# A change to a kernel

A Trainium2 kernel in raw Bass. Each change is traced through the code before it is run; then its result is given, and at the end why.

## The inputs

From the reference program:

~~~python
D_MODEL = 1024
BATCH = 1
SEQ = 2048
DEPTH = 1
DEC_BATCH = 1
DEC_SEQ = 32
PAST_LEN = 512
CHUNK = 64
MIX_WIDTH = D_MODEL
POOL_WIDTH = MIX_WIDTH // 2
POOL_WINDOWS = (2, 4, 8, 16)
POOL_GROUPS = len(POOL_WINDOWS)
POOL_GROUP_WIDTH = POOL_WIDTH // POOL_GROUPS
POOL_HIST = max(POOL_WINDOWS) - 1
SB_WIDTH = MIX_WIDTH - POOL_WIDTH
SB_HEAD_DIM = 64
SB_HEADS = SB_WIDTH // SB_HEAD_DIM
SB_SCALE = 1.0 / math.sqrt(SB_HEAD_DIM)
QBLOCK = 128
D_FF = int(math.ceil(8 * D_MODEL / 3 / 256)) * 256
DEEPNORM_ALPHA = (2 * DEPTH) ** 0.25
DEEPNORM_BETA = (8 * DEPTH) ** -0.25
LN_EPS = 1e-5
kernel_name = "pool_stickbreak_hybrid_stream_step"
_drawn_inputs = setup_inputs
def setup_inputs(seed: int = 0) -> dict:
    key = jax.random.key(seed)
    kk = jax.random.split(key, 20)
    f32 = jnp.float32
    nrm = lambda k, shape: jax.random.normal(k, shape, f32)
    v_col = jnp.concatenate([jnp.ones((POOL_WIDTH + 2 * SB_WIDTH,), f32),
                             jnp.full((SB_WIDTH,), DEEPNORM_BETA, f32)])
    return {
        "x_prompt": nrm(kk[0], (BATCH, SEQ, D_MODEL)),
        "x_sample": nrm(kk[1], (DEC_BATCH, DEC_SEQ, D_MODEL)),
        "cache_k": nrm(kk[2], (DEPTH, DEC_BATCH, PAST_LEN, SB_HEADS, SB_HEAD_DIM)),
        "cache_v": DEEPNORM_BETA * nrm(kk[3], (DEPTH, DEC_BATCH, PAST_LEN, SB_HEADS, SB_HEAD_DIM)),
        "state_pool": nrm(kk[4], (DEPTH, DEC_BATCH, POOL_HIST, POOL_WIDTH)),
        "c_prompt": nrm(kk[5], (BATCH, D_MODEL)),
        "c_sample": nrm(kk[6], (DEC_BATCH, D_MODEL)),
        "w_ada": 0.5 * D_MODEL ** -0.5 * nrm(kk[7], (DEPTH, D_MODEL, 6 * D_MODEL)),
        "b_ada": 0.02 * nrm(kk[8], (DEPTH, 6 * D_MODEL)),
        "w_in": D_MODEL ** -0.5 * nrm(kk[9], (DEPTH, D_MODEL, POOL_WIDTH + 3 * SB_WIDTH)) * v_col,
        "w_pool": POOL_GROUP_WIDTH ** -0.5 * nrm(kk[10], (DEPTH, POOL_GROUPS, POOL_GROUP_WIDTH, POOL_GROUP_WIDTH)),
        "pool_scale": 1.0 + 0.1 * nrm(kk[11], (DEPTH, POOL_WIDTH)),
        "w_o": DEEPNORM_BETA * MIX_WIDTH ** -0.5 * nrm(kk[12], (DEPTH, MIX_WIDTH, D_MODEL)),
        "ln1_g": 1.0 + 0.02 * nrm(kk[13], (DEPTH, D_MODEL)),
        "ln1_b": 0.02 * nrm(kk[14], (DEPTH, D_MODEL)),
        "w_gu": D_MODEL ** -0.5 * nrm(kk[15], (DEPTH, D_MODEL, 2 * D_FF)),
        "w_down": DEEPNORM_BETA * D_FF ** -0.5 * nrm(kk[16], (DEPTH, D_FF, D_MODEL)),
        "ln2_g": 1.0 + 0.02 * nrm(kk[17], (DEPTH, D_MODEL)),
        "ln2_b": 0.02 * nrm(kk[18], (DEPTH, D_MODEL)),
    }
def setup_inputs(seed=0):
    import zlib
    import numpy as np
    out = dict(_drawn_inputs(seed))
    spreads = {}
    factors = {'cache_k': 8.0,
     'cache_v': 7.297,
     'state_pool': 4.718,
     'pool_scale': 5.304,
     'ln1_g': 20.531,
     'ln1_b': 21.55,
     'ln2_g': 23.292,
     'ln2_b': 23.719,
     'w_gu': 3.612,
     'w_down': 3.615}
    for name, (base, spread) in spreads.items():
        noise = np.random.default_rng([zlib.crc32(name.encode()), seed]).standard_normal(out[name].shape)
        drawn = base * np.exp(spread * noise) if base else spread * noise
        out[name] = __import__('jax').numpy.asarray(drawn.astype(out[name].dtype))
    for name, factor in factors.items():
        out[name] = (out[name] * factor).astype(out[name].dtype)
    return out
~~~

## The kernel

This version passes the check below. Parts that the changes do not touch are left out, as marked.

~~~python
import concourse.bass as bass
from concourse import mybir
from contextlib import ExitStack
f32 = mybir.dt.float32
f16 = mybir.dt.float16
bf16 = mybir.dt.bfloat16
i32 = mybir.dt.int32
ALU = mybir.AluOpType
ACT = mybir.ActivationFunctionType
AX = mybir.AxisListType
RMAX = bass.bass_isa.ReduceOp.max
P = 128
D = 1024
KD = D // P
SEQ = 2048
NT = SEQ // P
TS = 32
# ... lines 18 to 26 left out
NF = FF // P
# ... lines 28 to 35 left out
def encoder_step(nc, x_prompt, x_sample, cache_k, cache_v, state_pool, c_prompt, c_sample,
                 w_ada, b_ada, w_in, w_pool, pool_scale, w_o, ln1_g, ln1_b,
                 w_gu, w_down, ln2_g, ln2_b,
                 y_prompt, y_sample, new_k_prompt, new_v_prompt, new_pool_prompt,
                 new_k_sample, new_v_sample, new_pool_sample):
    ctx = ExitStack()
    with ctx:
        def sb(name, shape, dt):
            return ctx.enter_context(nc.sbuf_tensor(name, shape, dt))
        def sem(name):
            return ctx.enter_context(nc.semaphore(name))
        q_s_dram = nc.dram_tensor("q_s_dram", (NPAIR, P, TS), f32).ap()
        k_s_dram = nc.dram_tensor("k_s_dram", (NPAIR, P, TS), f32).ap()
        q_hl_dram = nc.dram_tensor("q_hl_dram", (NPAIR, 2, P, SEQ), f16).ap()
        k_hl_dram = nc.dram_tensor("k_hl_dram", (NPAIR, 2, P, SEQ), f16).ap()
# ... lines 51 to 56 stand in the diff
        ln2_rows = sb("ln2_rows", [P, 2, D], f32)
        mod_t = sb("mod_t", [P, 6, KD, 2], f32)
        col = sb("col", [P, 88], f32)
        small = sb("small", [P, 112], f32)
        wmax = sb("wmax", [P, 40], f32)
        ones_r = sb("ones_r", [8, P], f32)
        cond_t = sb("cond_t", [P, KD, TS], f32)
        fold = sb("fold", [P, TS], f32)
        hidden_t = sb("hidden_t", [P, KD, 2, TOK], f16)
        WORK = 33400
        work = sb("work", [P, WORK], f32)
        ps = ctx.enter_context(nc.psum_tensor("ps", [P, 8, 512], f32))
        def w32(at, n):
            assert at + n <= WORK, (at, n)
            return work[:, at:at + n]
        def w16(at, n):
            assert at + n // 2 <= WORK, (at, n)
            return work[:, at:at + n // 2].bitcast(f16)
# ... lines 75 to 91 left out
        A_X = [w32(1024 * i, 1024) for i in range(6)] + [w32(22528, 1024), w32(23552, 1024)]
# ... lines 93 to 123 left out
        C_V = [w32(22576 + D * e, D).rearrange("p (i c) -> p i c", c=HD) for e in range(2)]
# ... lines 125 to 146 left out
        D_X1 = [w32(10240, 1024), w32(11264, 1024)]
        D_XH = [w32(12288, 1024), w32(13312, 1024)]
        D_HF = [w32(14352, 1024), w32(15376, 1024)]
        D_STAT = [w32(22544, 16), w32(22560, 16)]
        E_HID = w16(0, NF * 2 * 768).rearrange("p (j h t) -> p j h t", j=NF, h=2)
        E_X1 = [w32(16896 + 1024 * i, 1024) for i in range(3)]
        E_G2 = w32(19968, 2048).rearrange("p (b n) -> p b n", b=2)
        E_H = w32(22016, 384)
        E_STAT = [w32(22400 + 16 * i, 16) for i in range(3)]
        E_GRAW = [w32(22576, 2048), w32(16896, 2048)]
        E_GHL = [w16(24624 + 2048 * s, 4096).rearrange("p (h w k n) -> p h w k n", h=2, w=2, k=KD) for s in range(2)]
        E_TSUM = [w32(at, 512) for at in (30768, 31280, 18944, 19456)]
        E_THL = w16(28720, 4096).rearrange("p (q h n) -> p q h n", q=4, h=2)
        E_GS = [w16(24624 + 3584 * s, 7168).rearrange("p (q h k n) -> p q h k n", q=7, h=2, k=4) for s in range(2)]
        E_C1, E_C2, E_C3 = [w32(22016, 384), w32(31792, 384)], w32(32176, 384), w32(32560, 384)
# ... lines 162 to 175 stand in the diff
        mod_max, mod_ar, mod_set = sem("mod_max"), sem("mod_ar"), sem("mod_set")
        parts_copied, parts_sum = sem("parts_copied"), sem("parts_sum")
        dve = sem("dve_steps")
        pool_steps = sem("pool_steps")
        a_aggr, a_rstd, a_xhat = sem("a_aggr"), sem("a_rstd"), sem("a_xhat")
        a_tr, a_full, a_hi, a_lo = sem("a_tr"), sem("a_full"), sem("a_hi"), sem("a_lo")
        w_in_raw = [sem("w_in_raw0"), sem("w_in_raw1")]
        w_mx, w_ar, w_s, w_hi, w_lo = sem("w_mx"), sem("w_ar"), sem("w_s"), sem("w_hi"), sem("w_lo")
        proj_mm, proj_out = sem("proj_mm"), sem("proj_out")
        pooled_set, wpool_mm, wpool_out, rmax_set = sem("pooled_set"), sem("wpool_mm"), sem("wpool_out"), sem("rmax_set")
        pool_stored = sem("pool_stored")
        npool_mm, npool_out = sem("npool_mm"), sem("npool_out")
        q_stored = [sem("q_stored0"), sem("q_stored1")]
        k_stored = [sem("k_stored0"), sem("k_stored1")]
        t_hi, t_lo = sem("t_hi"), sem("t_lo")
# ... lines 191 to 218 left out
        gu_mm, sig_set, hid_set, hid_hi, hid_lo = sem("gu_mm"), sem("sig_set"), sem("hid_set"), sem("hid_hi"), sem("hid_lo")
        wd_raw = [sem(f"wd_raw{i}") for i in range(3)]
        wd_hi, wd_lo, dn_mm = sem("wd_hi"), sem("wd_lo"), sem("dn_mm")
        t_sum, tok_sum, c_set, add_set = sem("t_sum"), sem("tok_sum"), sem("c_set"), sem("add_set")
        gs_stored, gs_in = sem("gs_stored"), [sem("gs_in0"), sem("gs_in1")]
# ... lines 224 to 243 left out
        def tile_cols(t):
            return slice(t * P, t * P + P) if t < NT else slice(SEQ, TOK)
# ... lines 246 to 274 left out
        LN2_TILES = [*range(14), NT, *range(14, NT)]
        PASSES = [((0, 3), (1, 0), (2, 1)), ((3, 2), (4, 3), (5, 1)), ((6, 3), (7, 0), (8, 1)),
# ... lines 277 to 294 left out
        ALL_STORED = 64 * NF
        GS_STEPS = [(1, 0)] + [(q, j + (q == 1)) for j in range(NF) for q in (2, 6, 5, 7, 1, 4, 3)
                               if (q, j) != (1, NF - 1)]
        MM_AT = (2 * NF, 9 * NF, 16 * NF)
        GS_MM = {key: at + 1 for at, key in enumerate(GS_STEPS)}
        def product_n(grp, q, j):
            return MM_AT[grp - 1] + GS_MM[q, j]
        def copy_n(grp, c, j):
            return 3 * NF * (grp - 1) + 3 * j + c
        def add_n(grp, a, j):
            return 2 * NF * (grp - 1) + 2 * j + a
        def half_n(grp, half, j):
            return HID_AT[grp] + 2 * j + 2 - half
        def half_cols(grp, half):
            return E_BLKS[grp][half][0] - E_BLKS[grp][0][0]
        def half_width(grp):
            return E_BLKS[grp][0][1]
        def token_sum(q):
# ... lines 313 to 319 stand in the diff
            return ([(j, i) for j in range(whole) for i in range(len(PASSES[p]))] +
                    [(j, i) for i in range(len(PASSES[p])) for j in range(whole, NF)])
        DN_AT = {key: at + 1 for at, key in enumerate((p, j, i) for p in range(6) for j, i in down_steps(p))}
        def slab_used(g):
# ... lines 324 to 331 stand in the diff
        w_in_c = w_in[0].rearrange("(k p) (c n) -> c p k n", p=P, n=P)
        w_gu_c = w_gu[0].rearrange("(k p) (w j n) -> j w p k n", p=P, w=2, n=P)
        w_dn_c = w_down[0].rearrange("(j p) (c n) -> c p j n", p=P, n=P)
        nk_p = new_k_prompt[0, 0].rearrange("(i p) h d -> i p (h d)", p=P)
        nv_p = new_v_prompt[0, 0].rearrange("(i p) h d -> i p (h d)", p=P)
        nk_s = new_k_sample[0, 0].rearrange("t h d -> t (h d)")
        nv_s = new_v_sample[0, 0].rearrange("t h d -> t (h d)")
        flat_of = dict((
            ("g", w_gu[0].rearrange("a b -> (a b)").rearrange("(p n) -> p n", p=P)),
            ("d", w_down[0].rearrange("a b -> (a b)").rearrange("(p n) -> p n", p=P)),
            ("o", w_o[0].rearrange("a b -> (a b)").rearrange("(p n) -> p n", p=P))))
        MAXIMA = [("g", i) for i in range(22)] + [("d", i) for i in range(11)] + [("o", i) for i in range(4)] + [("v", 0)]
        MAX_OF = [0] * 4 + [4] * 4 + [3] * 7 + [1]
        MAX_AT = [sum(MAX_OF[:c]) for c in range(17)]
        w_ada_k = w_ada[0].rearrange("(k p) n -> p k n", p=P)
        block = ctx.enter_context(nc.Block())
        @block.sync
        def _(sp):
            sp.dma_start(A_CROW[0:KD, :], c_prompt.rearrange("b (k p) -> (b k) p", p=P)).then_inc(cond_in, 16)
            sp.dma_start(A_CROW[KD:2 * KD, :], c_sample.rearrange("b (k p) -> (b k) p", p=P)).then_inc(cond_in, 16)
            sp.dma_start(A_BROW[0:48, :], b_ada[0:1, :].rearrange("o (r p) -> (o r) p", p=P)).then_inc(cond_in, 16)
            def load_ada(s):
                sp.dma_start(A_WADA[:, s, :, :], w_ada_k[:, :, 256 * s:256 * (s + 1)]).then_inc(wada_in[s // 2], 16)
            def load_x(t):
                if t >= 8:
                    sp.wait_ge(a_tr, 8 * (t // 4 - 1))
# ... lines 358 to 366 stand in the diff
                load_x(t)
            for s in range(8):
                load_ada(s)
            sp.wait_ge(ada_mm, 1)
            load_w(0, 0)
            for t in (4, 6):
                load_x(t)
            load_w(1, 1)
            sp.dma_start(A_HISTROW[0:HIST, :], state_pool[0, 0]).then_inc(misc_in, 16)
            sp.dma_start(col[:, C_PSCALE:C_PSCALE + 4],
                         pool_scale[0].rearrange("(g p) -> p g", p=P),
                         allow_slow_non_contiguous=True).then_inc(misc_in, 16)
            sp.wait_ge(ada_mm, 8)
            sp.dma_start(B_WPOOL.rearrange("p (g n) -> p g n", g=4),
                         w_pool[0].rearrange("g p n -> p g n")).then_inc(misc_in, 16)
            for t in range(8, NT + 1, 2):
# ... lines 383 to 497 left out
            def load_ada_piece(i):
                if i:
                    sp.wait_ge(z_mm, 4 * ADA_AT[i - 1] + 1)
                sp.dma_start(C_ADA, w_ada_k[:, :, 2 * D + 256 * i:2 * D + 256 * (i + 1)]).then_inc(ada_in, 16)
# ... lines 502 to 531 left out
            sp.dma_start(D_X[0], xp_t[0]).then_inc(dx_in[0], 16)
# ... lines 533 to 537 left out
            sp.dma_start(D_X[1], xp_t[1]).then_inc(dx_in[1], 16)
# ... lines 539 to 542 left out
            def load_dx(t, s):
                sp.dma_start(D_X[s], xp_t[t]).then_inc(dx_in[s], 16)
# ... lines 545 to 562 left out
            sp.dma_start(D_X[0][0:TS, :], x_sample[0]).then_inc(dx_in[0], 16)
# ... lines 564 to 570 left out
            def next_gu(m):
                if m == 2:
                    sp.wait_ge(d_mm, NT + 1)
                    sp.wait_ge(d_x1, NT + 1)
# ... lines 575 to 580 left out
            def store_blocks(n):
                half = E_GHL[n % 2].rearrange("p h w k n -> p h (w k n)")
                sp.dma_start(gs_dram[n, :, 0], half[:, :, 0:512]).then_inc(gs_stored, 16)
                sp.dma_start(gs_dram[n, :, 1], half[:, :, 512:1024]).then_inc(gs_stored, 16)
                sp.dma_start(gs_dram[n, :, 6], half[:, :, 1536:2048]).then_inc(gs_stored, 16)
            def store_gs(m):
                sp.wait_ge(gu_lo, sum_n(m, 3))
                sp.wait_ge(gs_stored, stored_n(RAW_ORDER[RAW_POS[m] - 1]))
                if m < NF:
                    store_blocks(m)
                sp.dma_start(gs_dram[m % NF, :, 2:6], E_THL).then_inc(gs_stored, 16)
            def load_gs(j, first, last):
                sp.dma_start(E_GS[j % 2][:, first:last].rearrange("p q h k n -> p q h (k n)"),
                             gs_dram[j, :, first:last]).then_inc(gs_in[j % 2], 16)
            def x1_in(n):
                tile = LN2_TILES[n]
                if n >= 3:
                    sp.wait_ge(y_stored[n % 3], 16 * (n // 3))
                if tile == NT:
# ... lines 600 to 602 left out
            def y_out(n):
                tile = LN2_TILES[n]
                sp.wait_ge(e_y, n + 1)
                if tile == NT:
# ... lines 607 to 609 left out
            for grp in range(3):
                n0, g0 = 6 * grp, 2 * NF * grp
                for c in range(NF):
# ... lines 613 to 618 left out
                            next_gu(NF)
                        if c + 1 < NF:
                            store_gs(c + 1)
                        if c + 1 == T_MID:
                            store_gs(NF)
                    elif c + 2 < NF:
                        for q, first, last in ((2, 0, 2), (7, 2, 5), (3, 5, 7)):
                            sp.wait_ge(gu_mm, product_n(grp, q, c))
                            load_gs(c + 2, first, last)
                    if grp and 3 <= c < 6:
                        y_out(n0 - 3 + c - 3)
                    if grp and 8 <= c < 11:
                        x1_in(n0 + c - 8)
                first, second = PASSES[2 * grp], PASSES[2 * grp + 1]
                if grp == 0:
# ... lines 634 to 653 stand in the diff
            for n in (15, 16):
                y_out(n)
            for s in range(3):
                sp.wait_ge(y_stored[s], 16 * ((NT - s) // 3 + 1))
        @block.gpsimd
        def _(pool):
            own = Steps(pool, pool_steps)
            own.done(pool.memset(ident[:, :], 1.0))
            own.done(pool.memset(mask_b[:, :], FAR))
            own.wait()
            own.done(pool.affine_select(out=ident[:, :], in_=ident[:, :], compare_op=ALU.is_equal, fill=0.0,
                                        base=0, pattern=[[-1, P]], channel_multiplier=1))
            own.done(pool.affine_select(out=mask_b[:, :], in_=mask_b[:, :], compare_op=ALU.is_ge, fill=0.0,
                                        base=0, pattern=[[1, P]], channel_multiplier=-1))
            own.wait()
# ... lines 669 to 684 left out
            for t in range(NT + 1):
# ... lines 686 to 751 left out
            for t in range(NT + 1):
# ... lines 753 to 770 left out
                pool.wait_ge(e_aggr, n + 1)
                rstd(E_STAT[n % 3]).then_inc(e_rstd, 1)
            def token_sums(grp):
                n, c0 = half_width(grp), E_BLKS[grp][0][0]
                x, s1, s2 = [buf[:, 0:n] for buf in E_SUM]
                def part(k, side, hl):
                    return hidden_t[:, k, hl, c0 + side * n:c0 + side * n + n]
                def pool_step(out, a, b, op):
                    own.done(pool.tensor_tensor(out, a, b, op))
                    own.wait()
                def split(q, k, full):
                    k0, at = token_sum(q)
                    hi, lo = [hidden_t[:, k0 + k, hl, at:at + n] for hl in range(2)]
                    own.done(pool.tensor_copy(hi, full))
# ... lines 785 to 791 stand in the diff
                    pool_step(s1, x, s1, ALU.add)
                    own.done(split(1, k, s1))
                    pool_step(s2, part(k, 0, 0), part(k, 0, 1), ALU.add)
                    pool_step(x, s2, x, ALU.subtract)
                    own.done(split(3, k, x))
                    pool_step(s2, s1, s2, ALU.subtract)
                    own.done(split(2, k, s2))
                    pool_step(s1, part(4 + k, 0, 0), part(4 + k, 0, 1), ALU.add)
                    pool_step(s1, s1, s2, ALU.subtract)
                    own.done(split(4, k, s1))
                    own.wait()
                pool.memset(c1(C_SPARE), 0.0).then_inc(tok_sum, 1)
            for grp in range(3):
                for j in range(NF):
# ... lines 806 to 827 left out
        def _(act):
# ... lines 829 to 924 left out
            for c in range(8, 16):
# ... lines 926 to 929 left out
                elif c > 9:
# ... lines 931 to 933 left out
                elif 12 <= c < 14:
                    act.wait_ge(k_stored[s], 64)
                elif c >= 14:
# ... lines 937 to 955 left out
            def plus(m):
# ... lines 957 to 961 left out
                elif u == 2 and j == 0:
# ... lines 963 to 1031 left out
            def tile_d(t, s, first=False, rows=P, group=0):
                act.wait_ge(d_tr, t + 1)
                if not first:
# ... lines 1035 to 1037 left out
            def gu_split(n, s, used):
                act.wait_ge(*raw_in(n))
                if used is not None:
                    act.wait_ge(gu_mm, used)
                    act.wait_ge(gs_stored, stored_n(n - 2))
                act.activation(E_GHL[s][:, 0, :, :, :].rearrange("p w k n -> p (w k n)"), graw_home(n), ACT.Identity,
                               scale=c1(C_SGU)).then_inc(gu_hi, 1)
            def sum_split(m, pair):
                for i in range(2 * pair, 2 * pair + 2):
                    act.wait_ge(t_sum, 4 * RAW_POS[m] - 3 + i)
                    if m > 1 and i == 0:
                        act.wait_ge(gs_stored, stored_n(RAW_ORDER[RAW_POS[m] - 1]))
                    act.activation(E_THL[:, T_AT[i], 0, :], E_TSUM[i], ACT.Identity,
                                   scale=c1(C_SGU)).then_inc(gu_hi, 1)
            def hidden(grp, j, blk):
                m, n, cols = hid_n(grp, j, blk), blk_width(grp, blk), blk_cols(grp, blk)
                act.wait_ge(gu_mm, m)
# ... lines 1055 to 1061 left out
            def copy1(grp, j):
                n = half_width(grp)
                act.wait_ge(gu_mm, product_n(grp, 1, j))
                if j >= 2:
                    act.wait_ge(hid_set, half_n(grp, 0, j - 2))
                elif j == 1:
                    act.wait_ge(e_res, 6 * grp)
                act.activation(E_C1[j % 2][:, 0:n], ps[:, 3 * (j % 2), 0:n], ACT.Identity).then_inc(c_set, 1)
            def copy2(grp, j):
                n = half_width(grp)
                act.wait_ge(gu_mm, product_n(grp, 6, j))
# ... lines 1073 to 1075 left out
            def copy3(grp, j):
                n = half_width(grp)
                act.wait_ge(gu_mm, product_n(grp, 7, j))
# ... lines 1079 to 1089 left out
            def sigmoid2(grp, j):
                n = half_width(grp)
                act.wait_ge(gu_mm, product_n(grp, 4, j))
                act.wait_ge(add_set, add_n(grp, 2, j))
                act.activation(E_SIG2[:, 0:n], ps[:, 3 * (j % 2), 0:n], ACT.Sigmoid, scale=c1(C_F1)).then_inc(sig_set, 1)
            def high_half(grp, j, half):
                n, cols = half_width(grp), half_cols(grp, half)
                act.wait_ge(hid_set, half_n(grp, half, j))
                act.activation(E_HID[:, j, 0, cols:cols + n], (E_C2, E_C3)[half][:, 0:n],
                               ACT.Identity).then_inc(hid_hi, 1)
            def load_dn(g):
                if g >= 3:
                    act.wait_ge(wd_lo, g - 2)
                j = g % NF
                act.dma_start(draw_home(g), w_down[0, P * j:P * (j + 1), :]).then_inc(wd_raw[g % 3], 16)
            def dn_split(g):
# ... lines 1106 to 1112 stand in the diff
                act.activation(E_G2[:, b, :], ps[:, 4 + 2 * b:6 + 2 * b, :].rearrange("p a n -> p (a n)"),
                               ACT.Identity).then_inc(gate_set, 1)
            for t in range(15):
                if t == 14:
                    act.wait_ge(so_mm, 2)
                    act.activation(E_TMP, ps[:, 6:8, :].rearrange("p a n -> p (a n)"), ACT.Identity).then_inc(parts_copied, 1)
                tile_d(t, t % 2, t < 2)
                if t in (1, 2):
# ... lines 1121 to 1138 stand in the diff
                elif j + 1 < NF:
                    gu_split(j + 1, (j + 1) % 2, 2 * j)
                if j == NF - 2:
                    act.wait_ge(gu_lo, std_n(NF - 2))
                    act.wait_ge(t_sum, 4 * RAW_POS[NF - 2])
                    load_dn(0)
                    load_dn(1)
                hidden(0, j, 0)
                if j == 0:
                    tile_d(16, 0, False, TS, 1)
                if j + 1 < NF:
                    sum_split(j + 1, 0)
# ... lines 1151 to 1157 stand in the diff
                hidden(0, j, 1)
                if j + 1 < NF:
                    sum_split(j + 1, 1)
                if j + 1 == T_MID:
                    sum_split(NF, 0)
                    sum_split(NF, 1)
                if j == 0:
                    act.wait_ge(x1_stored[0], 144)
                    act.wait_ge(x1_stored[1], 128)
                    act.wait_ge(d_x1, NT + 1)
# ... lines 1168 to 1198 stand in the diff
            def step(ins):
                own.done(ins)
                own.wait()
            def pow2(src, s, f, n=1):
                t, e2, inv = small[:, 48:48 + n], small[:, 52:52 + n], small[:, 56:56 + n]
                step(v.tensor_scalar(t, src, 1e-30, 1e36, ALU.max, ALU.min))
                step(v.tensor_scalar(e2.bitcast(i32), t.bitcast(i32), 0x7F800000, None, ALU.bitwise_and))
                step(v.tensor_scalar(inv.bitcast(i32), e2.bitcast(i32), -1.0, float(0x7F000000), ALU.mult, ALU.add))
                own.done(v.tensor_scalar(s, inv, 2.0 ** TOP, None, ALU.mult))
                step(v.tensor_scalar(f, e2, 2.0 ** -TOP, None, ALU.mult))
            def abs_max(dst, src):
                return v.tensor_reduce(dst, src, AX.X, ALU.max, apply_absolute_value=True)
            def stats(x, stat, rows, aggr):
                own.done(v.bn_stats(stat[0:rows, 0:6], x[0:rows, 0:512]))
                step(v.bn_stats(stat[0:rows, 6:12], x[0:rows, 512:1024]))
# ... lines 1214 to 1220 stand in the diff
                v.wait_ge(a_rstd, t + 1)
                v.tensor_scalar(x, x, stat[:, 12:13], stat[:, 15:16], ALU.subtract, ALU.mult).then_inc(a_xhat, 1)
            def low_a(g, q):
                v.wait_ge(a_hi, 4 * g + q + 1)
                hi, lo = [hidden_t[:, 2 * q:2 * q + 2, half, BLK * g:BLK * (g + 1)] for half in range(2)]
                v.tensor_tensor(lo, A_FULL[:, q, :, :], hi, ALU.subtract).then_inc(a_lo, 1)
            own.done(v.memset(CT[:, :, :], 0.0))
            for s in range(8):
                own.done(v.memset(A_STAT[s], 1.0))
            own.wait()
            v.wait_ge(ssig, 1)
            v.tensor_tensor(CT[:, :, 0:2], ps[:, 6, 0:16].rearrange("p (b k) -> p k b", b=2),
                            A_CSIG.rearrange("p (b k) -> p k b", b=2), ALU.mult).then_inc(ct_set, 1)
            own.done(v.tensor_reduce(fold[:, :], ident.rearrange("p (i b) -> p b i", i=4), AX.X, ALU.add))
# ... lines 1235 to 1308 left out
            def pool_rows(g):
# ... lines 1310 to 1321 left out
                first = 16 + win - 1
                own.done(v.scalar_tensor_tensor(dst[:, first:UW], src[:, first:UW], 1.0 / win,
                                                B_U[:, first:UW], ALU.mult, ALU.subtract))
                step(v.tensor_tensor(dst[:, 16:first], src[:, 16:first], c1(C_INV, win - 1), ALU.mult))
                v.tensor_tensor(dst[:, 16:first], dst[:, 16:first], B_U[:, 16:first],
# ... lines 1327 to 1338 left out
            def weight_maxima(first, last):
                for n in range(first, last):
# ... lines 1341 to 1359 left out
            for g in range(4):
                for q in range(4):
                    t = 4 * g + 8 + q
                    if t <= NT:
                        stats_a(t, P if t < NT else TS)
# ... lines 1365 to 1367 left out
                    if t <= NT and (q == 3 or t == NT):
                        xhat_a(t, P if t < NT else TS)
# ... lines 1370 to 1548 left out
            def front_d(t):
                s, rows, group = t % 2, P if t < NT else TS, t // NT
                r, bank0 = slice(0, rows), 2 * s if t < NT else 6
# ... lines 1552 to 1560 left out
            def xhat_d(t):
                s, r = t % 2, slice(0, P if t < NT else TS)
# ... lines 1563 to 1567 left out
            def back_d(t):
                s, rows = t % 2, P if t < NT else TS
# ... lines 1570 to 1594 left out
            for t in range(NT + 1):
# ... lines 1596 to 1613 left out
            xhat_d(NT)
# ... lines 1615 to 1624 left out
            def gate1(grp, j):
                n = half_width(grp)
                v.wait_ge(gu_mm, product_n(grp, 2, j))
# ... lines 1628 to 1635 left out
            def up2(grp, j):
                n = half_width(grp)
                v.wait_ge(gu_mm, product_n(grp, 5, j))
# ... lines 1639 to 1649 left out
            def hidden1(grp, j):
                n = half_width(grp)
                v.wait_ge(gu_mm, product_n(grp, 3, j))
# ... lines 1653 to 1656 left out
            def dn_low(g):
                v.wait_ge(wd_hi, g + 1)
                home = E_DHL[slab_home(g)]
                v.scalar_tensor_tensor(home[:, 1, :], draw_home(g), c1(C_SWD), home[:, 0, :],
                                       ALU.mult, ALU.subtract).then_inc(wd_lo, 1)
            SLOT_OF = dict(pair for tiles in PASSES for pair in tiles)
            def rows_of(n):
                return slice(0, TS if LN2_TILES[n] == NT else P)
            def summed(n):
                r, bank0 = rows_of(n), 2 * SLOT_OF[n]
                group = 1 if LN2_TILES[n] == NT else 0
                if LN2_TILES[n] == NT:
                    v.wait_ge(parts_sum, 1)
                else:
                    v.wait_ge(dn_mm, tile_summed(n))
                if n:
                    v.wait_ge(e_res, n)
                v.tensor_tensor(E_TMP[r, :], ps[r, bank0:bank0 + 2, :].rearrange("p a n -> p (a n)"),
                                E_G2[r, group, :], ALU.mult).then_inc(e_mo, 1)
                v.wait_ge(e_mo, n + 1)
                v.wait_ge(e_x1[n % 3], 16 * (n // 3 + 1))
                v.scalar_tensor_tensor(E_X1[n % 3][r, :], E_X1[n % 3][r, :], ALPHA, E_TMP[r, :],
                                       ALU.mult, ALU.add).then_inc(e_res, 1)
            def parts_out(n):
                v.wait_ge(dn_mm, tile_summed(n))
                v.wait_ge(e_res, n)
                v.tensor_copy(E_TMP, ps[:, 2:4, :].rearrange("p a n -> p (a n)")).then_inc(parts_copied, 1)
            def counted(n):
                v.wait_ge(e_res, n + 1)
                r = rows_of(n)
                stats(E_X1[n % 3], E_STAT[n % 3], r.stop, e_aggr)
            def normed(n):
                r = rows_of(n)
                x, stat = E_X1[n % 3][r, :], E_STAT[n % 3][r, :]
                v.wait_ge(e_rstd, n + 1)
                step(v.scalar_tensor_tensor(x, x, stat[:, 12:13], ln2_rows[r, 0, :], ALU.subtract, ALU.mult))
                v.scalar_tensor_tensor(x, x, stat[:, 15:16], ln2_rows[r, 1, :],
                                       ALU.mult, ALU.add).then_inc(e_y, 1)
            v.wait_ge(ln_in, 64)
            for grp in range(3):
                g0 = 2 * NF * grp
                for j in range(NF):
                    if grp == 0:
# ... lines 1700 to 1704 left out
                        if j == NF - 1:
                            dn_low(0)
                            dn_low(1)
                        hidden(0, j, 1)
                        if j + 1 < NF:
                            sum_low(j + 1, 1)
                        if j + 1 == T_MID:
                            sum_low(NF, 0)
                            sum_low(NF, 1)
                        if j == 0:
                            for s in range(3):
                                own.done(v.memset(E_STAT[s], 1.0))
                            own.wait()
                        continue
                    gate1(grp, j)
# ... lines 1720 to 1748 stand in the diff
            for n, slot in PASSES[5]:
                summed(n)
                counted(n)
                normed(n)
        @block.tensor
        def _(pe):
            pe.wait_ge(consts_set, 1)
            pe.wait_ge(cond_in, 48)
            pe.transpose(ps[:, 6, 0:16], A_CROW[0:16, :], ident[0:16, 0:16]).then_inc(ct_mm, 1)
            pe.transpose(ps[:, 7, 64:112], A_BROW[0:48, :], ident[0:48, 0:48]).then_inc(ct_mm, 1)
            def turn_a(g, k):
                n = 8 * g + k
                pe.wait_ge(a_xhat, 4 * g + 4)
                if n >= 4:
                    pe.wait_ge(a_full, n - 3)
                for i in range(4):
                    mm = pe.transpose(ps[:, 4 + k % 4, P * i:P * (i + 1)], A_X[(4 * g + i) % 8][:, k * P:(k + 1) * P],
# ... lines 1766 to 1796 left out
            def project(c, s, first=False):
                pe.wait_ge(w_hi, c + 1)
                pe.wait_ge(w_lo, c + 1)
                for blk in range(5):
                    if first:
# ... lines 1802 to 1811 left out
                    if first and blk < 2:
                        for k in range(KD):
                            turn_a(blk + 2, k)
                    if first and blk == 2:
# ... lines 1816 to 1851 left out
            def turn_sample():
                pe.wait_ge(a_xhat, NT + 1)
                pe.wait_ge(a_full, 32)
                for k in range(KD):
                    mm = pe.transpose(ps[:, 4, TS * k:TS * (k + 1)], A_X[0][0:TS, k * P:(k + 1) * P], ident[0:TS, 0:TS])
# ... lines 1857 to 2051 left out
            for t in range(2, NT + 1):
                if t < NT:
# ... lines 2054 to 2071 left out
            bank_free = [(d_mo, NT - 1), (d_mo, NT), None, None]
# ... lines 2073 to 2075 left out
            def gate_up(grp, j):
# ... lines 2077 to 2079 left out
                for blk, (at, width) in enumerate(E_BLKS[grp]):
# ... lines 2081 to 2088 left out
                    mm.then_inc(gu_mm, 1)
                    if grp == 0 and j == 0:
                        turn(15 + blk, 1 - blk, D_XH, d_xhat, d_tr, 4, d_full, P if blk == 0 else TS)
            def product(grp, q, j):
# ... lines 2093 to 2098 left out
                elif q == 2 and j >= 2:
                    pe.wait_ge(add_set, add_n(grp, 1, j - 2))
                elif q == 5 and j >= 2:
                    pe.wait_ge(hid_set, half_n(grp, 0, j - 2))
                elif q in (6, 7, 4):
                    pe.wait_ge(c_set, copy_n(grp, {6: 1, 7: 2, 4: 3}[q], j))
                elif q == 3:
# ... lines 2106 to 2108 left out
                if q == 6 and j == 0:
                    pe.wait_ge(tok_sum, grp)
# ... lines 2111 to 2117 left out
                                       stop=(k == 3 and (wh, xh) == TERMS[-1]), skip_group_check=True)
                mm.then_inc(gu_mm, 1)
            def gate_turn2(b):
                pe.wait_ge(d_full, NT + 1)
                pe.wait_ge(d_mo, NT + 1)
                for k in range(KD):
                    mm = pe.transpose(ps[:, 4 + 2 * b + k // 4, (k % 4) * P:(k % 4 + 1) * P],
                                      mod_t[:, 5, k, b:b + 1].to_broadcast([P, P]), ident[:, :])
                mm.then_inc(gate_mm, 1)
                bank_free[2 + b] = (gate_set, b + 3)
            def down(p):
                grp = p // 2
                nb = len(E_BLKS[grp])
                for j, i in down_steps(p):
                    n, slot = PASSES[p][i]
# ... lines 2133 to 2141 stand in the diff
                        pe.wait_ge(hid_hi, HID_AT[grp + 1] - (0 if j else nb))
                        pe.wait_ge(hid_lo, HID_AT[grp + 1] - (0 if j else nb))
                    for half in range(2):
                        for term, (wh, xh) in enumerate(TERMS):
                            m = 3 * j + term
                            if tile == NT:
                                r, ends = TS * ((m + half) % 4), 4
                            else:
                                r, ends = 0, 1
                            mm = pe.matmul(ps[r:r + rows, 2 * slot + half, :], E_HID[:, j, xh, at:at + rows],
                                           E_DHL[slab_home(g)][:, wh, 512 * half:512 * (half + 1)],
                                           start=(m < ends), stop=(m >= 3 * NF - ends))
                    mm.then_inc(dn_mm, 1)
                    if p == 5 and (j, i) == (3, 1):
                        pe.wait_ge(parts_copied, 2)
                        fold_sample(2, parts_sum)
            for grp in range(3):
# ... lines 2159 to 2161 left out
                elif grp == 1:
                    pe.wait_ge(d_hi, NT + 1)
                    pe.wait_ge(d_lo, NT + 1)
# ... lines 2165 to 2178 left out
INPUTS = ["x_prompt", "x_sample", "cache_k", "cache_v", "state_pool", "c_prompt", "c_sample",
          "w_ada", "b_ada", "w_in", "w_pool", "pool_scale", "w_o", "ln1_g", "ln1_b",
          "w_gu", "w_down", "ln2_g", "ln2_b"]
OUTPUTS = [(1, SEQ, D), (1, TS, D), (1, 1, SEQ, NH, HD), (1, 1, SEQ, NH, HD), (1, 1, HIST, PW),
           (1, 1, TS, NH, HD), (1, 1, TS, NH, HD), (1, 1, HIST, PW)]
def kernel(**inputs):
# ... lines 2185 to 2189 left out
    for name in INPUTS:
        a = np.ascontiguousarray(inputs[name])
        arrays[f"in_{name}"] = a
        args.append(nc.dram_tensor(f"in_{name}", a.shape, mybir.dt.from_np(a.dtype), kind="ExternalInput").ap())
    for i, shape in enumerate(OUTPUTS):
        args.append(nc.dram_tensor(f"out_{i}", shape, f32, kind="ExternalOutput").ap())
# ... lines 2196 to 2198 left out
~~~

## The check

Each version is built for the chip and then run in the instruction-level simulator with its race detector on. The run must end, and the outputs must be finite and agree with the reference within bounds. A version can fail by a data race, a semaphore race, a deadlock, NaN or inf, wrong values, a read of memory that it has not written, or a refusal by the build. The simulator fills memory that was never written with NaN and refuses most reads of bytes that still belong to an earlier tile.

## Change 1, to the kernel above

~~~diff
--- before.py
+++ after.py
@@ -51,6 +51,7 @@
         pool_dram = nc.dram_tensor("pool_dram", (4, P, TOK), f32).ap()
         x1_dram = nc.dram_tensor("x1_dram", (TOK, D), f32).ap()
         gs_dram = nc.dram_tensor("gs_dram", (NF, P, 7, 2, 512), f16).ap()
+        dn_dram = nc.dram_tensor("dn_dram", (NF, P, 2, D), f16).ap()
         ident = sb("ident", [P, P], f32)
         ident_b = sb("ident_b", [P, P], bf16)
         mask_b = sb("mask_b", [P, P], bf16)
@@ -162,14 +163,14 @@
         E_SIG2 = w32(32944, 384)
         E_SUM = [w32(22576 + 384 * i, 384) for i in range(3)]
         E_DHL = [w16(at, 2048).rearrange("p (h n) -> p h n", h=2)
-                 for at in (24624, 25648, 26672, 27696, 22576, 23600)]
+                 for at in (24624, 25648, 26672, 27696, 22576, 23600, 28720, 29744, 30768)]
         E_DRAW = [w32(28720 + 1024 * i, 1024) for i in range(3)] + [w32(22576, 1024), w32(23600, 1024)]
         E_TMP = w32(31792, 1024)
         E_SIG, E_T = w32(31792, 384), w32(32176, 384)
         consts_set = sem("consts_set")
         cond_in = sem("cond_in")
         wada_in = [sem(f"wada_in{s}") for s in range(4)]
-        x_in = [sem(f"x_in{i}") for i in range(4)]
+        landed = [sem(f"landed{i}") for i in range(4)]
         misc_in, ln_in = sem("misc_in"), sem("ln_in")
         ct_mm, ct_set = sem("ct_mm"), sem("ct_set")
         ada_mm, ada_row, mod_turned = sem("ada_mm"), sem("ada_row"), sem("mod_turned")
@@ -313,7 +314,7 @@
             k0, c0 = {1: (0, 0), 2: (4, 0), 3: (0, 384), 4: (4, 384)}[q]
             return k0, c0
         def draw_home(g):
-            return E_DRAW[3 + g % 2] if g % (2 * NF) < 2 else E_DRAW[g % 3]
+            return E_DRAW[3 + g % 2] if g < 2 else E_DRAW[g % 3]
         LAST_SLABS = 6
         def down_steps(p):
             whole = NF - (LAST_SLABS if p == 5 else 0)
@@ -324,8 +325,23 @@
             return max(DN_AT[g // NF, g % NF, i] for i in range(len(PASSES[g // NF])))
         def tile_summed(n):
             return next(DN_AT[p, NF - 1, i] for p in range(6) for i in range(len(PASSES[p])) if PASSES[p][i][0] == n)
+        DN_PLACE = [0, 1, 2, 3, 6, 7, 8]
         def slab_home(g):
-            return g % 4 if g % (2 * NF) < 2 * NF - 2 else 4 + g % 2
+            grp, l = g // (2 * NF), g % (2 * NF)
+            if g < NF:
+                return g % 4
+            if l >= 2 * NF - 2:
+                return 4 + l % 2
+            return DN_PLACE[(l + (3 if grp == 0 else 0)) % 7]
+        DN_LANDED = [*wd_raw, *landed]
+        DN_IN, counts = {}, [8, 7, 7, 3, 2, 2, 2]
+        for g in range(NF, 6 * NF):
+            i = g % (2 * NF) % 7
+            counts[i] += 1
+            DN_IN[g] = (DN_LANDED[i], 16 * counts[i])
+        ALL_SPLIT = ALL_STORED + 16 * NF
+        def last_in(grp, homes):
+            return max(g for g in range(2 * NF * grp, 2 * NF * (grp + 1)) if slab_home(g) in homes)
         xp_t = x_prompt.rearrange("b (i p) d -> (b i) p d", p=P)
         x1_t = x1_dram[0:SEQ, :].rearrange("(i p) d -> i p d", p=P)
         yp_t = y_prompt.rearrange("b (i p) d -> (b i) p d", p=P)
@@ -358,9 +374,9 @@
                 if t < NT:
                     at = 1024 * (t % 8) if t % 8 < 6 else 22528
                     sp.dma_start(w32(at, 2048).rearrange("p (i d) -> p i d", i=2),
-                                 xp_t[t:t + 2].rearrange("i p d -> p i d")).then_inc(x_in[t % 8 // 2], 16)
+                                 xp_t[t:t + 2].rearrange("i p d -> p i d")).then_inc(landed[t % 8 // 2], 16)
                 else:
-                    sp.dma_start(A_X[0][0:TS, :], x_sample[0]).then_inc(x_in[0], 16)
+                    sp.dma_start(A_X[0][0:TS, :], x_sample[0]).then_inc(landed[0], 16)
             def load_w(c, s):
                 sp.dma_start(B_RAW[s].rearrange("p (k n) -> p k n", k=KD), w_in_c[c]).then_inc(w_in_raw[s], 16)
             for t in (0, 2):
@@ -634,20 +650,28 @@
                     sp.wait_ge(gu_mm, 2 * NF)
                     for n in range(3):
                         x1_in(n)
+                    for g in range(NF):
+                        sp.wait_ge(wd_lo, g + 1)
+                        sp.wait_ge(gs_stored, ALL_STORED + 16 * g)
+                        sp.dma_start(dn_dram[g], E_DHL[slab_home(g)]).then_inc(gs_stored, 16)
+                else:
+                    for l, q, j in ((0, 3, NF - 2), (1, 3, NF - 2), (2, 3, NF - 2), (3, 3, NF - 2),
+                                    (4, 6, NF - 1), (5, 7, NF - 1), (6, 3, NF - 1)):
+                        sp.wait_ge(gu_mm, product_n(grp, q, j))
+                        sp.dma_start(E_DHL[slab_home(g0 + l)], dn_dram[l]).then_inc(DN_IN[g0 + l][0], 16)
                 for j in range(NF):
                     if j in (8, 10, 13):
                         y_out(first[(8, 10, 13).index(j)][0])
                     if j in (15, 17, 19) and (15, 17, 19).index(j) < len(second):
                         x1_in(second[(15, 17, 19).index(j)][0])
                 if grp < 2:
-                    if grp == 0:
-                        sp.wait_ge(gs_stored, ALL_STORED)
-                    sp.wait_ge(dn_mm, slab_used(g0 + 2 * NF - 4))
+                    sp.wait_ge(dn_mm, slab_used(last_in(grp, (0,))))
                     load_gs(0, 0, 2)
-                    sp.wait_ge(dn_mm, slab_used(g0 + 2 * NF - 3))
+                    sp.wait_ge(dn_mm, slab_used(last_in(grp, (1, 2))))
                     load_gs(0, 2, 5)
+                    sp.wait_ge(dn_mm, slab_used(last_in(grp, (2, 3))))
                     load_gs(0, 5, 7)
-                    sp.wait_ge(wd_lo, g0 + 2 * NF)
+                    sp.wait_ge(dn_mm, slab_used(last_in(grp, (3, 6, 7, 8))))
                     load_gs(1, 0, 2)
                     load_gs(1, 2, 5)
                     load_gs(1, 5, 7)
@@ -785,7 +809,8 @@
                     own.wait()
                     return pool.tensor_tensor(lo, full, hi, ALU.subtract)
                 pool.wait_ge(gu_mm, MM_AT[grp - 1])
-                pool.wait_ge(wd_lo, 2 * NF * (grp - 1) + 2)
+                if grp == 1:
+                    pool.wait_ge(wd_lo, 2)
                 for k in range(4):
                     pool_step(x, part(k, 1, 0), part(k, 1, 1), ALU.add)
                     pool_step(s1, part(4 + k, 1, 0), part(4 + k, 1, 1), ALU.add)
@@ -1106,7 +1131,7 @@
                 act.wait_ge(wd_raw[g % 3], 16 * (g // 3 + 1))
                 act.activation(E_DHL[slab_home(g)][:, 0, :], draw_home(g), ACT.Identity,
                                scale=c1(C_SWD)).then_inc(wd_hi, 1)
-                if 2 <= g % (2 * NF) < 2 * NF - 2:
+                if 2 <= g < NF - 2:
                     load_dn(g + 2)
             def gate_rows(b):
                 act.wait_ge(gate_mm, b + 3)
@@ -1121,18 +1146,18 @@
                     sample_sigmoids(t - 1)
                 if t in (9, 12):
                     gu_split(t // 3 - 3, t // 3 - 3, None)
-            def first_slabs(g0):
-                dn_split(g0)
-                dn_split(g0 + 1)
-            def rest_of_slabs(g0):
-                if g0:
-                    load_dn(g0 + 3)
-                for g in range(g0 + 2, g0 + 2 * NF):
-                    if g0 + 4 <= g < g0 + 2 * NF - 2:
-                        act.wait_ge(dn_mm, slab_used(g - 4))
-                    elif g == g0 + 2 * NF - 2 and g0 < 4 * NF:
-                        act.wait_ge(tok_sum, g0 // (2 * NF) + 1)
-                    dn_split(g)
+            def load_split(g):
+                grp, l = g // (2 * NF), g % (2 * NF)
+                older = [o for o in range(2 * NF * grp, g) if slab_home(o) == slab_home(g)]
+                if older:
+                    act.wait_ge(dn_mm, slab_used(older[-1]))
+                if grp == 0:
+                    act.wait_ge(gs_stored, ALL_STORED + 16 * (g - NF + 1))
+                    if g == NF:
+                        act.wait_ge(wd_lo, NF)
+                if l >= 2 * NF - 2 and grp < 2:
+                    act.wait_ge(tok_sum, grp + 1)
+                act.dma_start(E_DHL[slab_home(g)], dn_dram[g % NF]).then_inc(DN_IN[g][0], 16)
             for j in range(NF):
                 if j == 0:
                     tile_d(15, 1, False, P, 0)
@@ -1151,7 +1176,8 @@
                 else:
                     act.wait_ge(gu_mm, 2 * NF - 2)
                     act.wait_ge(gs_stored, stored_n(NF - 2))
-                    first_slabs(0)
+                    dn_split(0)
+                    dn_split(1)
                     act.wait_ge(gs_stored, ALL_STORED)
                     load_dn(2)
                     load_dn(3)
@@ -1168,31 +1194,29 @@
                 if j in (1, 2):
                     gate_rows(j - 1)
             act.wait_ge(gu_mm, MM_AT[0])
-            rest_of_slabs(0)
+            for g in range(2, NF):
+                if g >= 4:
+                    act.wait_ge(dn_mm, slab_used(g - 4))
+                    act.wait_ge(gs_stored, ALL_STORED + 16 * (g - 3))
+                dn_split(g)
+            for g in range(NF, 2 * NF):
+                load_split(g)
             for grp in (1, 2):
                 g0 = 2 * NF * grp
                 copy1(grp, 0)
                 for j in range(NF):
                     if j:
                         high_half(grp, j - 1, 0)
-                    if j == NF - 2:
-                        load_dn(g0)
-                        load_dn(g0 + 1)
                     sigmoid1(grp, j)
                     copy2(grp, j)
-                    if j == NF - 1:
-                        act.wait_ge(gu_mm, product_n(grp, 3, NF - 2))
-                        first_slabs(g0)
                     copy3(grp, j)
                     if j + 1 < NF:
                         copy1(grp, j + 1)
-                    else:
-                        load_dn(g0 + 2)
                     sigmoid2(grp, j)
                     high_half(grp, j, 1)
                 high_half(grp, NF - 1, 0)
-                act.wait_ge(gu_mm, MM_AT[grp])
-                rest_of_slabs(g0)
+                for l in range(7, 2 * NF):
+                    load_split(g0 + l)
         @block.vector
         def _(v):
             own = Steps(v, dve)
@@ -1214,7 +1238,7 @@
                 v.memset(small[:, 64:65], 0.0)
                 v.bn_aggr(stat[0:rows, 12:14], stat[0:rows, 0:12]).then_inc(aggr, 1)
             def stats_a(t, rows=P):
-                v.wait_ge(x_in[t % 8 // 2], 16 * (t // 8 + 1))
+                v.wait_ge(landed[t % 8 // 2], 16 * (t // 8 + 1))
                 stats(A_X[t % 8], A_STAT[t % 8], rows, a_aggr)
             def xhat_a(t, rows=P):
                 x, stat = A_X[t % 8][0:rows, :], A_STAT[t % 8][0:rows, :]
@@ -1720,29 +1744,25 @@
                     gated1(grp, j)
                     if j < 3:
                         counted(6 * grp - 3 + j)
-                    if j == NF - 1:
-                        dn_low(g0)
-                        dn_low(g0 + 1)
                     up2(grp, j)
                     if j < 3:
                         normed(6 * grp - 3 + j)
                     hidden2(grp, j)
                     hidden1(grp, j)
                 first = [n for n, slot in PASSES[2 * grp]]
-                for g in range(g0 + 2, g0 + NF):
-                    dn_low(g)
-                for j in range(NF):
-                    dn_low(g0 + NF + j)
-                    if j == 2:
-                        for n in first:
-                            if LN2_TILES[n] == NT:
-                                parts_out(n)
-                            else:
-                                summed(n)
-                    if 3 <= j < 3 + 2 * len(first):
-                        (counted, normed)[(j - 3) % 2](first[(j - 3) // 2])
-                    if grp == 2 and j == 5:
-                        summed(first[2])
+                if grp == 0:
+                    for g in range(2, NF):
+                        dn_low(g)
+                for n in first:
+                    if LN2_TILES[n] == NT:
+                        parts_out(n)
+                    else:
+                        summed(n)
+                for n in first:
+                    if LN2_TILES[n] == NT:
+                        summed(n)
+                    counted(n)
+                    normed(n)
                 if grp < 2:
                     for n, slot in PASSES[2 * grp + 1]:
                         summed(n)
@@ -2133,9 +2153,11 @@
                     g, tile = NF * p + j, LN2_TILES[n]
                     rows = TS if tile == NT else P
                     at = (tile - 6 * grp) * P
-                    if i == 0:
+                    if i == 0 and p == 0:
                         pe.wait_ge(wd_hi, g + 1)
                         pe.wait_ge(wd_lo, g + 1)
+                    elif i == 0:
+                        pe.wait_ge(*DN_IN[g])
                     if j == 0:
                         free_banks(slot, (e_mo, n + 1))
                     if i == 0 and p % 2 == 0 and j in (0, NF - 1):
~~~

### Trace

1. Hunks, in order.
   - New `dn_dram` (NF, P, 2, D) f16. `E_DHL` grows by homes 6, 7, 8 at words 28720, 29744, 30768. `x_in` becomes `landed`.
   - `draw_home` and `slab_home` change. `DN_PLACE`, `DN_LANDED`, `DN_IN`, `ALL_SPLIT`, `last_in` are new.
   - SP: x loads increment `landed`. In group 0, the split slabs are stored to `dn_dram` on `gs_stored`. In groups 1 and 2, slabs 0..6 are reloaded. The `load_gs` gates change.
   - Pool: the `wd_lo` wait is kept only for grp 1.
   - ACT: raw loads only for g < NF; `load_split` issues the other reloads.
   - DVE: `dn_low` only for g < NF, and summing is regrouped.
   - PE: p > 0 waits on `DN_IN[g]`.

2. Constants. FF = 2816, so NF = 22. The slabs of group 0 are g = 0..43; g < 22 are split from raw weights, g = 22..43 are reloaded.

3. Do the starting `counts` `[8, 7, 7, 3, 2, 2, 2]` agree with the semaphores? `load_dn` runs for g = 0..21: residue 0 of 3 has 8 loads, residues 1 and 2 have 7 each. `landed[0]` counts t = 0, 8, 16, which is 3; the others count 2 each. They agree.

4. Homes in words. Home 6 is words 28720..29744, home 7 up to 30768, home 8 up to 31792, where `E_TMP` starts. In group 0 these three coincide with `E_DRAW[0..2]`. `load_split(22)` takes home 6 (`DN_PLACE[25 % 7]`, that is index 4). It waits `wd_lo` ≥ NF, so every raw slab has been read by both splitters. Loads 23 and 24 follow on the same ACT stream. That closes the raw overlap.

5. Homes in groups 1 and 2 against `E_GS`. Slot 0 is 24624..28208, slot 1 is 28208..31792. Homes 0..2 lie in slot 0 and wait product (3, NF-2), the last step on slot 0. Home 3 also covers slot 1's index 0, words 28208..28720. Product 1 of j = 21 stands in the step row of j = 20 ahead of its q = 3, so (3, 20) covers it if index 0 is q = 1; the operand line is left out. Home 6 waits q = 6, home 7 q = 7, home 8 q = 3 of j = 21, matching the block order implied by `((2, 0, 2), (7, 2, 5), (3, 5, 7))`.

6. Stores to `dn_dram`. SP runs `sp.wait_ge(wd_lo, g + 1)`, then `sp.wait_ge(gs_stored, ALL_STORED + 16 * g)`, then stores `E_DHL[slab_home(g)]`. `wd_lo` at g + 1 follows `wd_hi`, so both halves are written. Each store waits for the completion of the one before, so `gs_stored` ≥ ALL_STORED + 16(k+1) proves stores 0..k complete. A reload of slab 22 + k waits exactly that value, so reading `dn_dram[k]` is ordered after its write.

7. The other direction: may a home be overwritten while its store still reads it? In the split loop, g = 4 overwrites home 0 of slab 0 after `act.wait_ge(gs_stored, ALL_STORED + 16 * (g - 3))`, which is +16: store 0 is done. For g = 12, +144: stores 0..8, and slab 8 held home 0. For g = 21, +288: stores 0..17, and slab 17 held home 1. This loop is covered on every trip, but it leaves stores 18, 19, 20 and 21 unproven.

8. Now `load_split` over homes 0..3. g = 25: (25 + 3) % 7 = 0, home 0. `older` with home 0 is 0, 4, ..., 20, so the wait is `dn_mm` ≥ `slab_used(20)`. The other wait is `ALL_STORED + 16 * (g - NF + 1)` = ALL_STORED + 64, already met since split 21 needed +288. The load then writes home 0, whose last content, slab 20, is the source of SP's store of `dn_dram[20]`. That store completes at +336. No wait of the ACT stream up to g = 25 reaches beyond +288.

9. Is store 20 ordered before load 25 by another path? `slab_used(20)` comes from PE matmuls of pass 0; those on slab 20 wait `wd_hi` and `wd_lo` only. `wd_lo` ≥ 22 releases the store; it does not follow it. Loads 22..24 take homes 6, 7, 8 and wait +16, +32, +48. `ALL_SPLIT`, equal to ALL_STORED + 352, is defined, but no printed line waits on it. The store is on SP, the load on ACT, and the Trainium skill's DMA page states that nothing but the completion semaphore orders two DMAs. The path is open.

10. The same for its neighbours. g = 26 takes home 1 (slab 21, needs +352, has +80). g = 27 takes home 2 (slab 18, needs +304, has +96). g = 28 takes home 3 (slab 19, needs +320, has +112). Four write-after-read pairs lack an order. In time, a store of 512 KiB may well end before the matmuls of its slab do, so the numbers could come out right. The order is nevertheless absent.

11. `DN_IN` sharing. l = 35 and l = 42 both map to index 0 (`wd_raw[0]`), while their homes differ: home 4 is first taken by l = 42, so `older` is empty there. Load 41 waits slab 34's use, which does not show load 35 landed. Load 42 may thus be in flight with load 35 on one semaphore, and PE's wait for 35 could be filled by a mixture. Both are on the ACT queue, seven loads apart. By the skill's rule on two DMAs sharing a semaphore this is a second, weaker and later suspicion; l = 36 and 43 repeat it.

12. Deadlock? Load 29 waits slab 22's use, which of the reloads needs only load 22. The `tok_sum` wait at l = 42 depends on `gu_mm` and `wd_lo` ≥ 2. In group 2, `parts_out` precedes `summed` of tile NT, and PE reaches (3, 1) of pass 5 after banks freed by the first loop's `summed` calls. No cycle shows.

13. `load_gs` gates. `last_in` takes the latest slab over each home, and `dn_mm` is monotone along `DN_AT`. E_GS slot 0 covers homes 0..3, slot 1 homes 3, 6, 7, 8. All are listed.

14. Weighing. The certain fault is missing order, on every schedule, between SP's stores of slabs 18..21 out of homes 2, 3, 0, 1 and ACT's reloads 27, 28, 25, 26 into them. It comes before the shared-semaphore suspicion of step 11, in the second pass of group 0. The forecast is that the race detector reports a data race on `work` at home 0, load 25 against store 20; a semaphore race is the runner-up.

Verdict before the run: it fails with a data race (chance of passing: 10 in 100).

### Result

The version failed with a data race.

~~~text
RaceCondition: Single-core race (core 0)
WRITE(work) without proper synchronization with prior op READ(work) that updates gs_stored to 1744, but this WRITE only waited on gs_stored >= 1696. Both are SDMA packets (numbered per (queue, engine) ring, over the whole run, in the order their producers registered them): prior is packets on HWDGE queue of SP (qSPDynamicHW) engines 0,1,2,3,4,5,6,7,8,9,10,11,12,13,14,15 (#407 on engine 0); current is packets on HWDGE queue of Activation (qActDynamicHW) engines 0,1,2,3,4,5,6,7,8,9,10,11,12,13,14,15 (#25 on engine 0): different DMA queues, and nothing but a waited semaphore orders packets across [cut]
Prior Instruction I-797 :  SP DMACopy wait:S[gs_stored]>=1728 out=[dt.float16@dn_dram_set+5242880:[[2048, 128], [1, 2048]]] in=[dt.float16@work_set+49248:[[66800, 128], [1, 2048]]] queue=qSPDynamicHW mode=Copy oob_is_err=True cce_op=AluOpType.bypass single_packet=False ant_dge_precooked=True  update:S[gs_stored]+=16
Current Instruction I-6661 : ACT DMACopy wait:S[gs_stored]>=1472 out=[dt.float16@work_set+49248:[[66800, 128], [1, 2048]]] in=[dt.float16@dn_dram_set+786432:[[2048, 128], [1, 2048]]] queue=qActDynamicHW mode=Copy oob_is_err=True cce_op=AluOpType.bypass single_packet=False ant_dge_precooked=True  update:S[landed1]+=16
~~~

## Trying a fix

Step 8 found it: load 25, updating `landed1`, writes home 0 with 1696 proven, while store 20 reaches 1744. `ALL_SPLIT` (1760) before the reloads also covers homes 1 to 3. Step 11's slip is mended alongside: loads 42 and 43 must wait for slabs 35 and 36.

~~~diff
--- before.py
+++ after.py
@@ -1153,7 +1153,9 @@
                     act.wait_ge(dn_mm, slab_used(older[-1]))
                 if grp == 0:
-                    act.wait_ge(gs_stored, ALL_STORED + 16 * (g - NF + 1))
+                    act.wait_ge(gs_stored, ALL_SPLIT)
                     if g == NF:
                         act.wait_ge(wd_lo, NF)
+                if l >= 2 * NF - 2:
+                    act.wait_ge(dn_mm, slab_used(g - 7))
                 if l >= 2 * NF - 2 and grp < 2:
                     act.wait_ge(tok_sum, grp + 1)
~~~

All 22 stores end at 1760 and need nothing that follows ACT's first reload, so the wait cannot close a cycle. Slabs 35 and 36 are used before slab 42 is needed, even in pass 5, whose held tail begins at 38; their uses follow PE's waits on the shared semaphores. The remaining risk is a fault in left-out guards, such as those of `E_TMP` and the bank order, which the first race hid. Chance of passing: 80 in 100.

The patched version passed the check.

The run confirms that no race is left in the simulator; the patched version was not run on a chip. The patch cures the fault but adds more order than needed: loads 22 to 24 fill homes 6 to 8, which no store reads, yet now wait for all 22 stores, so their possible overlap with stores 18 to 21 is given up; split 21 had already waited for stores 0 to 17. The added `act.wait_ge(dn_mm, slab_used(g - 7))` was not tested alone, so its need is not proven by a run.

## Why change 1 failed

The rule, from the message and the Trainium skill's DMA page: DMAs on different queues are ordered only by a waited semaphore. A reload's old wait covered the slab of `dn_dram` that it reads, not the home that it overwrites; `slab_used` shows that PE is finished, not that the store has read. Before the change nothing stored these homes out, so `dn_mm` was enough. A chip has no order there either: a late store would put slab 3 bytes into `dn_dram[20]`, which later passes load. How often the timing hits is not run.

The trace in hindsight. Steps 7 to 9 decided it. One slip in step 9: "`wd_lo` ≥ 22 releases the store". Store 20 waits `wd_lo` ≥ 21 and `gs_stored` ≥ 1728; 22 belongs to store 21. Step 10's three further pairs recount correctly, but the message names none of them. Step 11's shared semaphore (35 with 42, 36 with 43) is not settled by either result; the patched version orders each later load after the earlier slab's use, which follows PE's wait. Step 5's index order rested on left-out lines.

To carry over. When a change adds a DMA that stores a buffer out, check that every later write to that buffer, by a DMA or by a compute engine, is ordered after the store's read. For a store on the SP or ACT queue, as here, that takes a wait for the store's completion count or a wait that implies it, beside the order after the compute readers and, for a reload, after the write of its source. For such stores, only within one ring does a later packet's write follow an earlier packet's read without a wait.
